# A change to a kernel

A Trainium2 kernel in raw Bass. Each change is traced through the code before it is run; then its result is given, and at the end why.

## The inputs

From the reference program:

~~~python
D_MODEL = 1024
BATCH = 1
SEQ = 256
DEPTH = 1
PLE_DIM = 256
EPS = 1e-6
GDN_HEADS = 8
GDN_DK = 128
GDN_DV = 128
GDN_CONV = 4
GDN_CHUNK = 64
GDN_QK = GDN_HEADS * GDN_DK
GDN_V = GDN_HEADS * GDN_DV
FOX_HEADS = 16
FOX_HD = 64
FOX_W = FOX_HEADS * FOX_HD
FOX_QBLOCK = 128
N_EXPERTS = 64
TOP_K = 8
D_EXPERT = 256
D_SHARED = 256
ROUTED_SCALE = 2.5
MOE_TOKEN_BLOCK = 128
IN_SPLITS = (2 * GDN_QK + GDN_V, GDN_V, GDN_HEADS, GDN_HEADS, 3 * FOX_W, FOX_HEADS, 2 * D_MODEL)
D_IN = 2 * GDN_QK + 2 * GDN_V + 2 * GDN_HEADS + 3 * FOX_W + FOX_HEADS + 2 * D_MODEL
kernel_name = 'hybrid_gdn_fox_moe_block'
_drawn_inputs = setup_inputs
def setup_inputs(seed: int = 0) -> dict:
    key = jax.random.key(seed)
    ks = jax.random.split(key, 32)
    f32 = jnp.float32
    L = DEPTH
    def nrm(k, shape, fan_in):
        return jax.random.normal(k, shape, f32) * (fan_in ** -0.5)
    def gain(k, shape):
        return 1.0 + 0.05 * jax.random.normal(k, shape, f32)
    dt = jnp.exp(jax.random.uniform(ks[5], (L, GDN_HEADS), f32, math.log(1e-3), math.log(0.1)))
    return {
        'x': jax.random.normal(ks[0], (BATCH, SEQ, D_MODEL), f32),
        'p': jax.random.normal(ks[1], (DEPTH, BATCH, SEQ, PLE_DIM), f32),
        'norm_mix': gain(ks[2], (L, D_MODEL)),
        'w_in': nrm(ks[3], (L, D_MODEL, D_IN), D_MODEL),
        'conv_w': nrm(ks[4], (L, GDN_CONV, 2 * GDN_QK + GDN_V), GDN_CONV),
        'a_log': jnp.log(jax.random.uniform(ks[6], (L, GDN_HEADS), f32, 1.0, 16.0)),
        'dt_bias': dt + jnp.log(-jnp.expm1(-dt)),
        'gdn_norm': gain(ks[7], (L, GDN_DV)),
        'fox_f_bias': 3.0 + 0.5 * jax.random.normal(ks[8], (L, FOX_HEADS), f32),
        'q_norm': gain(ks[9], (L, FOX_HD)),
        'k_norm': gain(ks[10], (L, FOX_HD)),
        'w_branch_gdn': nrm(ks[11], (L, GDN_V, D_MODEL), GDN_V),
        'w_branch_fox': nrm(ks[12], (L, FOX_W, D_MODEL), FOX_W),
        'w_out': nrm(ks[13], (L, D_MODEL, D_MODEL), D_MODEL),
        'norm_ffn': gain(ks[14], (L, D_MODEL)),
        'w_router': nrm(ks[15], (L, D_MODEL, N_EXPERTS), D_MODEL),
        'router_bias': 0.01 * jax.random.normal(ks[16], (L, N_EXPERTS), f32),
        'we_gate': nrm(ks[17], (L, N_EXPERTS, D_MODEL, D_EXPERT), D_MODEL),
        'we_up': nrm(ks[18], (L, N_EXPERTS, D_MODEL, D_EXPERT), D_MODEL),
        'we_down': nrm(ks[19], (L, N_EXPERTS, D_EXPERT, D_MODEL), D_EXPERT),
        'ws_gate': nrm(ks[20], (L, D_MODEL, D_SHARED), D_MODEL),
        'ws_up': nrm(ks[21], (L, D_MODEL, D_SHARED), D_MODEL),
        'ws_down': nrm(ks[22], (L, D_SHARED, D_MODEL), D_SHARED),
        'w_ple': nrm(ks[23], (L, PLE_DIM, D_MODEL), PLE_DIM),
        'ple_norm': gain(ks[24], (L, D_MODEL)),
        'ple_gate_norm': gain(ks[25], (L, D_MODEL)),
        'w_ple_gate': nrm(ks[26], (L, D_MODEL, D_MODEL), D_MODEL),
    }
def setup_inputs(seed=0):
    import zlib
    import numpy as np
    out = dict(_drawn_inputs(seed))
    spreads = {}
    factors = {'ple_norm': 3.012, 'ple_gate_norm': 7.603}
    for name, (base, spread) in spreads.items():
        noise = np.random.default_rng([zlib.crc32(name.encode()), seed]).standard_normal(out[name].shape)
        drawn = base * np.exp(spread * noise) if base else spread * noise
        out[name] = jnp.asarray(drawn.astype(out[name].dtype))
    for name, factor in factors.items():
        out[name] = (out[name] * factor).astype(out[name].dtype)
    return out
~~~

## The kernel

This version passes the check below. Parts that the changes do not touch are left out, as marked.

~~~python
from contextlib import ExitStack
import concourse.bass as bass
from concourse import mybir
P = 128
F32 = mybir.dt.float32
BF16 = mybir.dt.bfloat16
ALU = mybir.AluOpType
ACT = mybir.ActivationFunctionType
AX = mybir.AxisListType
S, D = 256, 1024
NT = S // P
KC = D // P
# ... lines 13 to 16 left out
EPS = 1e-6
# ... lines 18 to 52 left out
def bank_fills():
    f = ["ncols", "xT.0.0", "xT.0.1", "xT.1.0", "xT.1.1"]
# ... lines 55 to 94 left out
    opened, turn, at = [0] * 8, {}, {}
# ... lines 96 to 99 left out
        at[name] = (b, opened[b])
        opened[b] += 1
    return at, opened
def program(nc, x, p, norm_mix, w_in, conv_w, a_log, dt_bias, gdn_norm, fox_f_bias, q_norm, k_norm,
            w_branch_gdn, w_branch_fox, w_out, norm_ffn, w_router, router_bias, we_gate, we_up, we_down,
            ws_gate, ws_up, ws_down, w_ple, ple_norm, ple_gate_norm, w_ple_gate, out):
    ctx = ExitStack()
    with ctx:
        def sb(name, shape, dt=F32):
            return ctx.enter_context(nc.sbuf_tensor(name, shape, dt))
        def sem(name):
            return ctx.enter_context(nc.semaphore(name))
        bank = [ctx.enter_context(nc.psum_tensor(f"bank{i}", [P, 512], F32)) for i in range(8)]
        h = sb("h", [P, NT, D])
        actT = sb("actT", [P, KC, S])
        ident = sb("ident", [P, P])
        masks = sb("masks", [P, 4 * P])
        ones, tri, stri, negm = (masks[:, P * i:P * i + P] for i in range(4))
        nhalf = sb("nhalf", [P, 32])
        cols = sb("cols", [P, P])
        bias3 = sb("bias3", [P, 32])
        nega = sb("nega", [P, GH])
        rbias = sb("rbias", [P, NE])
        NX = NE + LOOKAHEAD
        posx = sb("posx", [P, NT, NX])
        gparts = sb("gparts", [P, NT, NX, 3], BF16)
        iota = sb("iota", [P, CAP])
        onehot = sb("onehot", [P, NT * 2 * CAP], BF16)
        own_gate = sb("own_gate", [P, 12])
        gpart = sb("gpart", [P, 12])
        identb = sb("identb", [P, P], BF16)
        pick = sb("pick", [48, 16], BF16)
        gb3 = sb("gb3", [P, 2, 3, 16], BF16)
        cf3 = sb("cf3", [P, NT, 3, 16], BF16)
        passes = sb("passes", [P, 3], mybir.dt.int32)
        gslot = sb("gslot", [P, 1])
        wsm = sb("wsm", [P, KC, 32])
        wrt = sb("wrt", [P, KC, NE])
        stat_used = [0]
        stat = sb("stat", [P, 1000])
        def stats(n):
            lo = stat_used[0]
            stat_used[0] += n
            assert stat_used[0] <= 1000
            return stat[:, lo:lo + n]
        A_WORDS = 45056
        arena = sb("arena", [P, A_WORDS])
        def at(lo, n):
            assert lo + n <= A_WORDS
            return arena[:, lo:lo + n]
        wring = [at(i * KC * WT, KC * WT).rearrange("p (c n) -> p c n", c=KC) for i in range(A_SLOTS)]
        R1 = A_SLOTS * KC * WT
        R2, RZ, RF = R1 + 6144, R1 + 12288, R1 + 14336
        TDT = RF + 6144
        TLT, TMT, TX, TV, TPB = (TDT + 2048 * i for i in range(1, 6))
        def prob(lo, n=16):
            return at(lo, n * P).rearrange("p (b t) -> p b t", b=n)
        qkvT = prob(R1, 48).rearrange("p (c n) t -> p c (n t)", n=NT)
        qk = at(R2, 4096).rearrange("p (n c) -> p n c", n=NT)
        vbeta = prob(R2 + 4096)
        zs = at(RZ, 2048).rearrange("p (n c) -> p n c", n=NT)
# ... lines 161 to 167 stand in the diff
        xblk = at(TPB + BLK * BLK, BLK * BLK)[0:NR, :]
        vblk = at(TMT, BLK * BLK)[0:NR, :]
        rank1 = at(TMT + BLK * BLK, 256)[0:NR, :]
        p5 = at(TMT, 2 * GH * BLK).rearrange("p (b t) -> p b t", b=2 * GH)
        p6 = at(TMT + 2 * GH * BLK, 2 * GH * 2 * BLK).rearrange("p (b t) -> p b t", b=2 * GH)
        lbox, xbox, vbox = (nc.dram_tensor(q, (NB, 2 * GH, BLK, BLK), F32, kind="Internal").ap() for q in ("lbox", "xbox", "vbox"))
        kbe = prob(TLT, 8)
        s1 = prob(TLT + 1024, 8)
        qgT, wTn = prob(TX, 8), prob(TX + 1024, 8)
        u0, u1 = prob(TPB, 8), prob(TPB + 1024, 8)
        oa = at(TMT, 2048).rearrange("p (n c) -> p n c", n=NT)
        oT = at(R2 + 4096, 2048).rearrange("p (c t) -> p c t", c=KC)
        merge = at(R2, 4096).rearrange("p (n c) -> p n c", n=NT)
        foxT = at(R1, 4096).rearrange("p (c t) -> p c t", c=16)
        scores = [at(RF + 384 * i, 384) for i in range(4)]
        probsT = [at(RF + 3072 + 384 * i, 384) for i in range(2)]
        cbm = at(TDT, 6144).rearrange("p (f k) -> p f k", f=FH)
        ofT = at(TX, 2048).rearrange("p (c t) -> p c t", c=KC)
        mix = at(R1 + 4096, 2048).rearrange("p (n c) -> p n c", n=NT)
        mixf = at(TDT, 2048).rearrange("p (n c) -> p n c", n=NT)
        mixT = at(36864, 2048).rearrange("p (c t) -> p c t", c=KC)
        pair_at = [24576, 12288, 0]
        ering = [at(lo, PAIR_WORDS) for lo in pair_at]
        gu_in = [r[:, 0:4 * EW].rearrange("p (m e w) -> p m e w", m=2, e=2) for r in ering]
        d_in = [r[:, 4 * EW:6 * EW].rearrange("p (e w) -> p e w", e=2) for r in ering]
        D0, D1, D2 = (lo + 4 * EW for lo in pair_at)
        B0 = 3 * PAIR_WORDS
        hparts = at(B0, 3072).bitcast(BF16).rearrange("p (k n c) -> p k n c", k=3, n=NT)
        ngain = at(B0 + 2048, D)
        e_t = at(B0 + 3072, 2048).rearrange("p (n c) -> p n c", n=NT)
        xg = at(B0 + 5120, D).rearrange("p (c s) -> p c s", c=KC)
        y = at(B0 + 6144, D)
        wple = at(B0 + 5120, 2048).rearrange("p (c d) -> p c d", c=2)
        p_t = at(B0 + 7168, 512).rearrange("p (n c) -> p n c", n=NT)
        pT = at(B0 + 7680, 512).rearrange("p (c t) -> p c t", c=2)
        hid, sil = at(B0 + 7168, 256), at(B0 + 7424, 256)
        hidT = at(B0 + 7680, 256).rearrange("p (c t) -> p c t", c=2)
        spare = actT[:, :, :].rearrange("p c t -> p (c t)")
        spreads = sb("spreads", [P, SLOTS * P], BF16)
        spread = [spreads[:, P * i:P * i + P] for i in range(SLOTS)]
        spread_last = spare[:, 256:256 + P]
        yhigh, ymid = masks[:, :].bitcast(BF16), wrt[:, :, :].rearrange("p c n -> p (c n)").bitcast(BF16)
        ylow = [at(B0 + 7936, 256).bitcast(BF16), wsm[:, :, :].rearrange("p c n -> p (c n)").bitcast(BF16)]
        yparts = [[yhigh[:, WT * j:WT * j + WT], ymid[:, WT * j:WT * j + WT], ylow[j]] for j in range(2)]
        hn = at(D0, 2048).rearrange("p (n c) -> p n c", n=NT)
        plen, ejunk = at(D0 + 2048, D), at(D0 + 3072, 512)
        sgw = at(D1, EW).rearrange("p (c f) -> p c f", c=KC)
        suw = h[:, :, :].rearrange("p n c -> p (n c)").rearrange("p (c f) -> p c f", c=KC)
        sdw = h[:, :, :].rearrange("p n c -> p (n c)").rearrange("p (c d) -> p c d", c=2)
        shid = [actT[:, 0:2, n * P:n * P + P] for n in range(NT)]
        shidT = [actT[:, 2:4, n * P:n * P + P] for n in range(NT)]
        wpg = [at(pair_at[2] + i * HC * D, HC * D).rearrange("p (c n) -> p c n", c=HC) for i in range(2)]
        gt = at(D2, 2048).rearrange("p (n c) -> p n c", n=NT)
        GC = KC // 2
        GBLOCKS = ((0, 0, 0, WT), (0, 1, WT, D), (1, 1, WT, D), (1, 0, 0, S), (1, 0, S, WT))
# ... lines 223 to 232 left out
        wdif = [at(lo, HC * WT).rearrange("p (c n) -> p c n", c=HC) for lo in (R1, R1, TV, TPB, R1 + 2048)]
# ... lines 234 to 237 left out
        x_loaded = [sem(f"x_loaded{n}") for n in range(NT)]
# ... lines 239 to 242 left out
        consts = sem("consts")
# ... lines 244 to 249 left out
        sumsq = sem("sumsq")
        rinv_made = sem("rinv_made")
        xn_ready = sem("xn_ready")
# ... lines 253 to 337 left out
        ss_x = [stats(NT) for _ in range(3)]
        rinv_x = [stats(NT) for _ in range(3)]
# ... lines 340 to 378 left out
        def _(sp):
            for n in range(NT):
                sp.dma_start(h[:, n, :], x[0, n * P:n * P + P, :]).then_inc(x_loaded[n], 16)
# ... lines 382 to 504 left out
            load_first_down(1, 0, d_loaded[1])
            def load_pairs(lo, hi):
                with sp.Fori(lo, hi) as k:
                    for s in range(SLOTS):
                        load_pair(s, bass.ds(k * 6 + (6 + 2 * s), 2), k * SLOTS + (s + 1))
            load_pairs(0, 2)
            load_pair(0, slice(18, 20), 7)
            sp.wait_ge(sup_filled, NT)
            sp.dma_start(sdw, ws_down[0].rearrange("(q c) d -> q c d", c=2)).then_inc(sdw_loaded, 16)
            for s in range(1, SLOTS):
                load_pair(s, slice(18 + 2 * s, 20 + 2 * s), s + 7)
            load_pairs(3, PAIRS // SLOTS - 1)
            for i in range(PAIRS // SLOTS * SLOTS, PAIRS):
                load_pair(i % SLOTS, slice(2 * i, 2 * i + 2), i - SLOTS + 1, i == PAIRS - 1)
            sp.wait_ge(passes_ready, 1)
            np_sp = sp.value_load(passes[0:1, 0:1], min_val=1, max_val=P // CAP)
            with sp.If(np_sp > 1):
                with sp.Fori(1, np_sp) as r:
                    with sp.Fori(0, PAIRS // SLOTS) as k:
                        for s in range(SLOTS):
                            load_pair(s, bass.ds(k * 6 + 2 * s, 2), r * PAIRS + k * SLOTS + (s - 1))
                    for i in range(PAIRS // SLOTS * SLOTS, PAIRS):
                        load_pair(i % SLOTS, slice(2 * i, 2 * i + 2), r * PAIRS + (i - 1), i == PAIRS - 1)
            sp.wait_ge(pgu_filled, sp.value_load(passes[0:1, 2:3], min_val=PAIRS - 2, max_val=PAIRS * (P // CAP) - 2))
            for j in range(2):
                sp.dma_start(wpg[j], w_ple_gate[0].rearrange("(c q) n -> q c n", q=P)[:, HC * j:HC * j + HC, :]).then_inc(wpg_loaded[j], 16)
            for i, (n, _, lo, hi) in enumerate(GBLOCKS):
                sp.wait_ge(out_ready, i + 1)
                sp.dma_start(out[0, n * P:(n + 1) * P, lo:hi], gt[:, n, lo:hi]).then_inc(out_stored, 16)
            sp.wait_ge(out_stored, 16 * len(GBLOCKS))
        @block.gpsimd
        def _(pool):
            g = nc.gpsimd
            steps = [0]
            def seq(ins):
                steps[0] += 1
                ins.then_inc(pool_step, 1)
                pool.wait_ge(pool_step, steps[0])
            def select(t, src, op, fill, base, pattern, mult):
                return g.affine_select(out=t, in_=src, compare_op=op, fill=fill, base=base, pattern=pattern, channel_multiplier=mult)
            g.memset(ident[:, :], 0.0).then_inc(pool_step, 1)
            g.memset(ones[:, :], 1.0).then_inc(pool_step, 1)
            g.memset(nhalf[:, :], -0.5).then_inc(pool_step, 1)
            g.memset(bias3[:, 8:16], 0.0).then_inc(pool_step, 1)
            g.memset(negm[:, :], 0.0).then_inc(pool_step, 1)
            steps[0] = 5
            pool.wait_ge(pool_step, 5)
            select(ident[:, :], ident[:, :], ALU.not_equal, 1.0, 0, [[-1, P]], 1).then_inc(consts, 1)
            g.iota(iota[:, :], [[1, CAP]], base=0, channel_multiplier=0, allow_small_or_imprecise_dtypes=True).then_inc(consts, 1)
            og = own_gate[:, :].rearrange("p (b k) -> p b k", b=4)
            seq(select(og, ones[:, 0:12].rearrange("p (b k) -> p b k", b=4), ALU.is_ge, 0.0, 0, [[-CAP, 4], [0, 3]], 1))
            select(og, og, ALU.is_ge, 0.0, CAP - 1, [[CAP, 4], [0, 3]], -1).then_inc(gate_mask, 1)
            pool.wait_ge(consts, 1)
            def roots(k):
                for n in range(NT):
# ... lines 560 to 566 stand in the diff
            select(negm[:, :], negm[:, :], ALU.is_ge, MASKED, 0, [[-1, P]], 1).then_inc(consts, 1)
            seq(g.memset(pick[:, :], 0.0))
            for k in range(3):
                ins = select(pick[:, :], pick[:, :], ALU.not_equal, 1.0, -16 * k, [[-1, 16]], 1)
                if k < 2:
                    seq(ins)
            ins.then_inc(pick_made, 1)
            g.memset(xi[:, :, :], 0.0).then_inc(zeroed, 1)
            g.memset(vi[:, :, :], 0.0).then_inc(zeroed, 1)
            wait_filled(pool, "xT.1.1")
            seq(g.memset(xblk, 0.0))
            g.memset(xblk[:, 0:BLK * BLK:BLK + 1], 1.0).then_inc(zeroed, 1)
            for i, (j, n) in enumerate(TQ_ORDER):
                pool.wait_ge(qkss, i + 1)
                v = qk_ri[:, n, 4 * j:4 * j + 4]
                seq(g.tensor_scalar(v, qk_ss[:, n, 4 * j:4 * j + 4], 1.0, EPS, ALU.mult, ALU.add))
                ins = g.tensor_tensor(v, v, nhalf[:, 0:4], ALU.pow)
                if j < 2:
                    seq(ins)
                    ins = g.tensor_scalar(v, v, DK ** -0.5, 0.0, ALU.mult, ALU.add)
                ins.then_inc(qkrinv, 1)
            for n in range(NT):
                pool.wait_ge(fss, n + 1)
                seq(g.tensor_scalar(f_ri[:, n, :], f_ss[:, n, :], 1.0 / FD, EPS, ALU.mult, ALU.add))
                g.tensor_tensor(f_ri[:, n, :], f_ri[:, n, :], nhalf[:, :], ALU.pow).then_inc(frinv, 1)
            pool.wait_ge(oss, 1)
            pool.wait_ge(qkrinv, 8)
            oss3, ori3 = (q.rearrange("p (n h) -> p n h", n=NT) for q in (o_ss, o_ri))
            seq(g.tensor_tensor(ori3, oss3, rq, ALU.mult))
            seq(g.tensor_tensor(ori3, ori3, rq, ALU.mult))
            seq(g.tensor_scalar(o_ri, o_ri, 1.0 / DK, EPS, ALU.mult, ALU.add))
            seq(g.tensor_tensor(o_ri, o_ri, nhalf[:, 0:16], ALU.pow))
            g.tensor_tensor(ori3, ori3, rq, ALU.mult).then_inc(orinv, 1)
            roots(1)
            for n in range(NT):
                pool.wait_ge(ess, 2 * n + 2)
                seq(g.tensor_tensor(e_ri[:, n:n + 1], e_ss[:, 2 * n:2 * n + 1], e_ss[:, 2 * n + 1:2 * n + 2], ALU.add))
                seq(g.tensor_scalar(e_ri[:, n:n + 1], e_ri[:, n:n + 1], 1.0 / D, EPS, ALU.mult, ALU.add))
                g.tensor_tensor(e_ri[:, n:n + 1], e_ri[:, n:n + 1], nhalf[:, 0:1], ALU.pow).then_inc(erinv, 1)
            roots(2)
        @block.scalar
        def _(act):
            a = nc.scalar
            steps = [0]
            def seq(ins):
                steps[0] += 1
                ins.then_inc(act_step, 1)
                act.wait_ge(act_step, steps[0])
            def squares(k, src, junk, ready=None):
                for n in range(NT):
                    if ready is None:
                        act.wait_ge(x_loaded[n], 16)
                    else:
                        act.wait_ge(h_ready, ready[n])
                    a.activation(junk[:, n, :], src[:, n, :], ACT.Square, accum_out=ss_x[k][:, n:n + 1]).then_inc(sumsq, 1)
            def drain(name, dst, func=ACT.Copy, cols_used=512, **kw):
                wait_filled(act, name)
# ... lines 624 to 630 stand in the diff
            for c in range(4):
                ins = a.activation(actT[:, 4 + c, P:S], ps("xT.1.1")[:, c * P:c * P + P], ACT.Copy, scale=dve_cols[:, c:c + 1])
            ins.then_inc(drained[place["xT.1.1"][0]], 1)
            drain("smallT", narrowT, cols_used=S)
            act.wait_ge(logs_ready, 1)
            seq(a.activation(t_s, t_s, ACT.Exp, scale=-1.0))
            a.activation(l_s, t_s, ACT.Ln, bias=1.0).then_inc(soft, 1)
            a.activation(beta, u_s[:, :, 8:16], ACT.Exp, scale=-1.0).then_inc(soft, 1)
            a.activation(nega[:, :], nega[:, :], ACT.Exp).then_inc(soft, 1)
            def turned(i):
                j, n = TQ_ORDER[i]
                nm = f"tq.{n}.{j}"
                if n == 1 or j > 1:
                    wait_filled(act, nm)
                    a.activation(qk[:, n, WT * j:WT * j + WT], ps(nm)[:, :], ACT.Copy).then_inc(tq_copied, 1)
                if i > 3:
                    act.wait_ge(qkss, i - 3)
                drain(nm, sq[i % 4], ACT.Square)
            for c in range(12):
                if c > 3:
                    turned(c - 4)
                wait_drained(act, f"qkv.{c}")
                v = qkvT[:, 2 * c:2 * c + 2, :]
                a.activation(v, v, ACT.Silu).then_inc(conv_done, 1)
                if c == 8:
                    act.wait_ge(gstat, 1)
                    a.activation(eg_s, gb[:, 0:16], ACT.Exp).then_inc(geg, 1)
                    a.activation(et_s, gtail, ACT.Exp).then_inc(geg, 1)
                    for j in range(4):
                        act.wait_ge(d_ready, j + 1)
                        a.activation(dT[:, 4 * j:4 * j + 4, :], dT[:, 4 * j:4 * j + 4, :], ACT.Exp).then_inc(dexp_ready, 1)
            for j in range(6):
                for n in range(NT):
                    drain(f"fox.{j}.{n}", fox[:, n, WT * j:WT * j + WT])
            def halves(name, dst, lo, scale):
                wait_filled(act, name)
                for q in (0, 2 * BLK):
                    rows_ = slice(q + lo, q + lo + BLK)
                    ins = a.activation(dst(rows_, q), ps(name)[rows_, :].rearrange("p (b t) -> p b t", b=2 * GH), ACT.Copy, scale=scale)
                ins.then_inc(drained[place[name][0]], 1)
            def keep(p, i):
                act.wait_ge(half_filled, 3 * p + i + 1)
                a.activation((m1, m5)[i][p], ps(f"{PAIRED[p]}.{'AC'[i]}")[:, :], ACT.Copy).then_inc(kept, 1)
            def activate(p, func, n, j):
                name, v = PAIRED[p], result(p, n, j)
                if (n, j) == (0, 0):
                    drain(f"{name}.A", v, func)
                    return
                if n * j:
                    act.wait_ge(c11_made, p + 1)
                else:
                    wait_drained(act, f"{name}.{'C' if j else 'D'}")
                a.activation(v, v, func).then_inc(activated, 1)
            halves("P5", lambda rows_, q: p5[rows_, :, :], BLK, 1.0)
# ... lines 685 to 770 left out
            squares(1, h, hn, (2, 4))
# ... lines 772 to 774 left out
            def first_part(n):
                act.wait_ge(xn_ready, NT + 2 * n + 2)
# ... lines 777 to 831 left out
            def finish(r):
# ... lines 833 to 839 left out
                for n in range(NT):
                    act.wait_ge(hsum_left, n + 1)
                    act.wait_ge(hsum_right, n + 1)
                    a.activation(hn[:, n, :], hsum[:, n, :], ACT.Square, accum_out=ss_x[2][:, n:n + 1]).then_inc(sumsq, 1)
# ... lines 844 to 846 left out
                act.wait_ge(rinv_made, 3 * NT)
                for i, (n, _, lo, hi) in enumerate(GBLOCKS):
                    act.wait_ge(gjoined, (1, 3, 5, 6, 7)[i])
                    a.activation(gt[:, n, lo:hi], gt[:, n, lo:hi], ACT.Sigmoid, scale=rinv_x[2][:, n:n + 1]).then_inc(sg_ready, 1)
# ... lines 851 to 858 left out
        def _(pe):
            t = nc.tensor
            def open_bank(name):
                b, turn = place[name]
                if turn > 0:
                    pe.wait_ge(drained[b], turn)
                return bank[b]
            def close(ins, name):
                ins.then_inc(filled[place[name][0]], 1)
            def transposes(name, srcs, rows_in=P):
                o = open_bank(name)
                for i, v in enumerate(srcs):
                    w = v.shape[1]
                    ins = t.transpose(o[0:w, i * P:i * P + rows_in], v, ident[0:rows_in, 0:rows_in])
                close(ins, name)
            def part_transposes(name, srcs):
                o = open_bank(name)[0:48, 0:P].bitcast(BF16)
                for i, v in enumerate(srcs):
                    ins = t.transpose(o[:, i * P:i * P + P], v.rearrange("p k b -> p (k b)"), identb[:, :])
                close(ins, name)
            def project(name, w, n, lhs=actT):
                o = open_bank(name)
                for c in range(KC):
                    ins = t.matmul(o[:, :], lhs[:, c, n * P:n * P + P], w[:, c, :], start=(c == 0), stop=(c == KC - 1))
                close(ins, name)
            def weights(k):
                pe.wait_ge(w_loaded[k % A_SLOTS], 16 * (k // A_SLOTS + 1))
                return wring[k % A_SLOTS]
            def half_product(o, lhs, rhs, fresh, chunks=range(HC)):
                for c in chunks:
                    ins = t.matmul(o[:, :], lhs[:, c, :], rhs[:, c, :], start=fresh and c == 0, stop=c == HC - 1, skip_group_check=not fresh)
                return ins
            def product(p, k):
                name, l = PAIRED[p], LEFT[p]
                a00, a01, _, a11 = token_blocks(l)
                b00, b01, b10, b11 = halves_of(p)
                if k == 1:
                    weights(W_PAIRED + 2 * p)
                    half_product(open_bank(f"{name}.A"), a00, b00, True).then_inc(half_filled, 1)
                if k == 5:
                    pe.wait_ge(s_made, 4 * l + 1)
                    pe.wait_ge(t_made, 4 * p + 1)
                    half_product(open_bank(f"{name}.C"), tok[l][0], wdif[p], True).then_inc(half_filled, 1)
                if k == 2:
                    pe.wait_ge(kept, 2 * p + 1)
                    close(half_product(ps(f"{name}.A"), a01, b10, False), f"{name}.A")
                if k == 6:
                    pe.wait_ge(s_made, 4 * l + 3)
                    pe.wait_ge(t_made, 4 * p + 3)
                    half_product(open_bank(f"{name}.B"), tok[l][2], b00, True).then_inc(half_filled, 1)
                if k == 3:
                    pe.wait_ge(s_made, 4 * l + 4)
                    pe.wait_ge(kept, 2 * p + 2)
                    weights(W_PAIRED + 2 * p + 1)
                    close(half_product(ps(f"{name}.C"), tok[l][3], b11, False), f"{name}.C")
                if k == 7:
                    pe.wait_ge(t_made, 4 * p + 2)
                    pe.wait_ge(u_made, p + 1)
                    close(half_product(ps(f"{name}.B"), tok[l][1], b01, False), f"{name}.B")
                if k == 4:
                    pe.wait_ge(t_made, 4 * p + 4)
                    close(half_product(open_bank(f"{name}.D"), a11, wdif[p], True), f"{name}.D")
            pe.wait_ge(consts, 1)
            pe.wait_ge(nmix_loaded, 16)
            transposes("ncols", [nrows], 8)
            for _ in range(16):
                t.transpose(bank[7][:, 0:P], ident[:, :], ident[:, :])
# ... lines 926 to 932 stand in the diff
                transposes(name, [qkvT[:, c, n * P:n * P + P] for c in range(4 * j, 4 * j + 4)])
            def spread_rows(name):
                kind, j = name.split(".")
                row = gT3 if kind == "gb" else bT3
                pe.wait_ge(pick_made, 1)
                wait_drained(pe, f"{kind}T")
                o = open_bank(name)
                for i in range(4):
                    ins = t.matmul(o[:, i * P:i * P + P], bc(pick[:, 4 * int(j) + i], 1, P), row, start=True, stop=True)
                close(ins, name)
            def problems(name, lhs, rhs, hs=range(4)):
                o = open_bank(name)
                for i, b in enumerate(hs):
                    ins = t.matmul(o[:, i * P:i * P + P], lhs(b), rhs(b), start=True, stop=True)
                close(ins, name)
            def qTb(b):
                return qkvT[:, b % GH, b // GH * P:b // GH * P + P]
            def kTb(b):
                return qkvT[:, GH + b % GH, b // GH * P:b // GH * P + P]
            def key_products(name):
                kind, j = name.split(".")
                problems(name, kTb, kTb if kind == "kk" else qTb, range(4 * int(j), 4 * int(j) + 4))
            def beside(name):
                kind = name.split(".")[0]
                if kind == "tq":
                    convolved(name)
                elif kind == "bb":
                    spread_rows(name)
                elif kind == "bbT":
                    pe.wait_ge(bk_split, 1)
                    part_transposes("bbT", [gb3[:, 1]])
                else:
                    key_products(name)
            def small_columns():
                wait_drained(pe, "smallT")
                pe.wait_ge(folds_made, 1)
                o = open_bank("small")
                for n in range(NT):
                    ins = t.matmul(o[:, 32 * n:32 * n + 32], narrowT[:, n * P:n * P + P], fold32[:, :], start=True, stop=True)
                close(ins, "small")
            for c2 in range(12):
                if c2 == 0:
                    pe.wait_ge(first_loaded, 16)
                    w = wring[0]
                else:
                    w = weights(W_QKV + c2 // 2)
                o = open_bank(f"qkv.{c2}")
                for i in range(2):
                    col = (2 * c2 + i) % 4 * P
                    for c in range(KC):
                        if c2 + i == 0 and c % 4 == 0:
                            for n in range(NT):
                                wait_drained(pe, f"xT.{n}.{c // 4}")
                        ins = t.matmul(o[:, i * S:i * S + S], w[:, c, col:col + P], actT[:, c, :], start=(c == 0), stop=(c == KC - 1))
                    if (c2, i) == (1, 0):
# ... lines 988 to 992 left out
                if c2 == 0:
                    pe.wait_ge(small_loaded, 32)
                    o = open_bank("smallT")
# ... lines 996 to 1000 left out
                if c2 == 2:
                    pe.wait_ge(logs_ready, 2)
                    pe.wait_ge(consts, 6)
                    o = open_bank("cum")
# ... lines 1005 to 1026 left out
            def corner32(name, lhs, rhs):
                o = open_bank(name)
# ... lines 1029 to 1033 left out
            def corner64(name, lhs, rhs, out):
                o = open_bank(name)
# ... lines 1036 to 1069 left out
            def two(name, terms, hs):
                o = open_bank(name)
# ... lines 1072 to 1085 left out
            def key_decays(*js):
                wait_drained(pe, "cT")
                for j in js:
                    o = open_bank(f"cb.{j}")
# ... lines 1090 to 1119 left out
            def products(g):
                o = [open_bank(f"s.{2 * g + i}") for i in range(2)]
# ... lines 1122 to 1134 left out
            def first_chunks():
                a00, _, _, _ = token_blocks(LEFT[YF_])
                weights(W_PAIRED + 2 * YF_)
                half_product(open_bank("yf.A"), a00, halves_of(YF_)[0], True, (0, 1))
            products(0)
            products(1)
            for g in range(8):
# ... lines 1142 to 1155 left out
                o = open_bank(name)
# ... lines 1157 to 1173 left out
            def embedding(n, j):
                o = open_bank(f"e.{n}.{j}")
# ... lines 1176 to 1194 left out
            def normed_columns(n):
                for j in range(2):
                    pe.wait_ge(xn_ready, NT + 2 * n + j + 1)
# ... lines 1198 to 1207 left out
            o = open_bank("routerT")
# ... lines 1209 to 1225 left out
            def shared_columns(n):
                for c in range(2):
                    ins = t.transpose(bank[6][:, n * DE + c * P:n * DE + c * P + P], shid[n][:, c, :], ident[:, :])
# ... lines 1229 to 1235 left out
            open_bank("sg")
# ... lines 1237 to 1239 left out
            o = open_bank("router")
# ... lines 1241 to 1247 left out
            o = open_bank("rank")
# ... lines 1249 to 1289 left out
            def pair(s, prev, before, turn, e2, splits, opening=False, last_up=None):
# ... lines 1291 to 1323 left out
                for c in range(2):
                    ins = t.transpose(bank[7][:, c * P:c * P + P], hid[:, c * P:c * P + P], ident[:, :])
# ... lines 1326 to 1387 left out
            def finish(r):
# ... lines 1389 to 1396 left out
                for j in range(2):
                    for n in range(NT):
                        pe.wait_ge((hsum_left, hsum_right)[j], n + 1)
                        for c in range(4):
                            ins = t.transpose(bank[2 * n + j][:, c * P:c * P + P], hsum[:, n, (4 * j + c) * P:(4 * j + c + 1) * P], ident[:, :])
                        ins.then_inc(hidT_filled, 1)
                pe.wait_ge(wpg_loaded[0], 16)
                def gate_product(o, lhs, rhs, fresh=True):
                    for c in range(GC):
                        ins = t.matmul(o, lhs[:, c, :], rhs[:, c, :], start=fresh and c == 0, stop=c == GC - 1, skip_group_check=not fresh)
                    ins.then_inc(pg_filled, 1)
                pe.wait_ge(hT_first, 1)
                gate_product(bank[4][:, :], actT[:, 0:GC, 0:P], gb00)
                pe.wait_ge(hT_ready, 1)
                pe.wait_ge(wpg_loaded[1], 16)
                gate_product(bank[5][:, :], actT[:, GC:KC, 0:P], gb10)
                pe.wait_ge(gtok_made, 1)
                pe.wait_ge(gdif_made, 1)
                gate_product(bank[6][:, :], gtok[0], gdif)
                pe.wait_ge(gtok_made, 3)
                pe.wait_ge(gdif_made, 2)
                gate_product(bank[7][:, :], gtok[2], gb00)
                pe.wait_ge(gtok_made, 4)
                pe.wait_ge(gkept, 2)
                gate_product(bank[6][:, :], gtok[3], gb11, False)
                pe.wait_ge(gdif_made, 3)
                pe.wait_ge(gjoined, 2)
                gate_product(bank[7][:, :], gtok[1], gb01, False)
                pe.wait_ge(gdif_made, 4)
                pe.wait_ge(hT_ready, 2 * NT - 1)
                for half in range(2):
                    gate_product(bank[half][:, 0:S], actT[:, GC:KC, P:S], gdif[:, :, half * S:half * S + S])
            with pe.If(np_pe < 2):
                finish(1)
            with pe.Else():
                with pe.Fori(1, np_pe) as r:
                    pe.wait_ge(y_ready[1], r * PAIRS)
                    pe.wait_ge(phidT_ready, r * PAIRS)
                    pe.wait_ge(place_ready, r * PAIRS)
                    gather(r * PAIRS + 1)
                    places(slice(0, 2))
                    first_pair(r)
                    triples(r)
                    last_pair(r)
                finish(np_pe)
        @block.vector
        def _(dve):
            v = nc.vector
            steps = [0]
            def step(ins):
                steps[0] += 1
                ins.then_inc(dve_step, 1)
                return steps[0]
            def seq(ins):
                dve.wait_ge(dve_step, step(ins))
            def close(ins, name):
                ins.then_inc(drained[place[name][0]], 1)
            def blocks4(name, n=4):
# ... lines 1455 to 1464 stand in the diff
                wait_filled(dve, nm)
                close(v.tensor_tensor(actT[:, 4 * j:4 * j + 4, n * P:n * P + P], blocks4(nm), bc(cols[:, R_NMIX + 4 * j:R_NMIX + 4 * j + 4], 2, P), ALU.mult), nm)
            wait_filled(dve, "cols")
            seq(v.tensor_copy(cols[:, 0:R_ALL], ps("cols")[:, 0:R_ALL]))
            close(v.tensor_scalar(cols[:, R_QN:R_QN + 1], cols[:, R_QN:R_QN + 1], FD ** -0.5, None, ALU.mult), "cols")
            wait_drained(dve, "cols")
            def split(q, done):
                g2, r2 = gb[:, 16 * q:16 * q + 16], gb_rest[:, 16 * q:16 * q + 16]
                seq(v.tensor_copy(gb3[:, q, 0, :], g2))
                seq(v.tensor_tensor(r2, g2, gb3[:, q, 0, :], ALU.subtract))
                seq(v.tensor_copy(gb3[:, q, 1, :], r2))
                v.tensor_tensor(gb3[:, q, 2, :], r2, gb3[:, q, 1, :], ALU.subtract).then_inc(done, 1)
            def square_sum(i):
                j, n = TQ_ORDER[i]
                wait_drained(dve, f"tq.{n}.{j}")
                v.tensor_reduce(qk_ss[:, n, 4 * j:4 * j + 4], sq[i % 4].rearrange("p (a b) -> p a b", a=4), AX.X, ALU.add).then_inc(qkss, 1)
            for fold, k in ((fold32, 32), (fold64, NE)):
                v.tensor_reduce(fold[:, :], ident[:, :].rearrange("p (b j) -> p j b", j=k), AX.X, ALU.add).then_inc(folds_made, 1)
            for c2 in range(12):
                nm = f"qkv.{c2}"
                wait_filled(dve, nm)
                for s in range(4):
                    for i in range(2):
                        ct = 2 * c2 + i
                        wcol = cols[:, R_CONV + 24 * (3 - s) + ct:R_CONV + 24 * (3 - s) + ct + 1]
                        src = ps(nm)[:, i * S:i * S + S - s]
                        dst = qkvT[:, ct, s:S]
                        if s == 0:
                            k = step(v.tensor_scalar(dst, src, wcol, None, ALU.mult))
                        else:
                            dve.wait_ge(dve_step, k - 1 + i if s == 1 else k - 1)
                            ins = v.scalar_tensor_tensor(out=dst, in0=src, scalar=wcol, in1=dst, op0=ALU.mult, op1=ALU.add)
                            if s == 3 and i == 1:
                                close(ins, nm)
                            else:
                                k = step(ins)
                if c2 == 0:
                    dve.wait_ge(bias_loaded, 48)
                    dve.wait_ge(consts, 1)
                    wait_filled(dve, "small")
                    close(v.tensor_tensor(u_s, ps("small")[:, 0:64].rearrange("p (n c) -> p n c", n=NT), bc(bias3[:, :], 1, NT), ALU.add), "small")
                    wait_drained(dve, "small")
                    seq(v.tensor_scalar(t_s, u_s, -1.0, None, ALU.mult))
                    v.tensor_tensor(t_s, t_s, u_s, ALU.max).then_inc(logs_ready, 1)
                if c2 == 1:
                    dve.wait_ge(soft, 3)
                    seq(v.tensor_scalar(t_s[:, :, 0:8], u_s[:, :, 0:8], 0.0, None, ALU.max))
                    seq(v.tensor_tensor(t_s[:, :, 0:8], t_s[:, :, 0:8], l_s[:, :, 0:8], ALU.add))
                    seq(v.tensor_scalar(nega[:, :], nega[:, :], -1.0, None, ALU.mult))
                    seq(v.tensor_tensor(la[:, :, 0:8], t_s[:, :, 0:8], bc(nega[:, :], 1, NT), ALU.mult))
                    seq(v.tensor_scalar(t_s[:, :, 16:32], u_s[:, :, 16:32], 0.0, None, ALU.min))
                    v.tensor_tensor(la[:, :, 8:24], t_s[:, :, 16:32], l_s[:, :, 16:32], ALU.subtract).then_inc(logs_ready, 1)
                    seq(v.tensor_scalar(beta, beta, 1.0, None, ALU.add))
                    seq(v.reciprocal(beta, beta))
                if c2 == 2:
# ... lines 1520 to 1547 left out
                if c2 == 9:
                    dve.wait_ge(consts, 6)
# ... lines 1550 to 1661 left out
            for n in range(NT):
                for half in range(2):
# ... lines 1664 to 1666 left out
                    seq(v.tensor_tensor(at(TPB, 1024), src, src, ALU.mult))
                    ins = v.tensor_reduce(f_ss[:, n, 16 * half:16 * half + 16], at(TPB, 1024).rearrange("p (a b) -> p a b", a=16), AX.X, ALU.add)
# ... lines 1669 to 1704 left out
            for n in range(NT):
# ... lines 1706 to 1709 left out
                seq(v.tensor_tensor(at(TPB, 1024), oa[:, n, :], oa[:, n, :], ALU.mult))
                ins = v.tensor_reduce(o_ss[:, 8 * n:8 * n + 8], at(TPB, 1024).rearrange("p (a b) -> p a b", a=8), AX.X, ALU.add)
# ... lines 1712 to 1864 left out
            def normed(n):
                dve.wait_ge(rinv_made, NT + n + 1)
                for j in range(2):
                    cs_ = slice(HC * j, HC * j + HC)
                    v.scalar_tensor_tensor(out=hn[:, n, WT * j:WT * j + WT].rearrange("p (c q) -> p c q", c=HC),
                                           in0=h[:, n, :].rearrange("p (q c) -> p c q", c=KC)[:, cs_, :], scalar=rinv_x[1][:, n:n + 1],
                                           in1=ngain.rearrange("p (q c) -> p c q", c=KC)[:, cs_, :], op0=ALU.mult, op1=ALU.mult).then_inc(xn_ready, 1)
# ... lines 1872 to 1885 left out
            def rest_of_parts(n):
                dve.wait_ge(first_parts, n + 1)
                dve.wait_ge(xn_ready, 3 * NT)
# ... lines 1889 to 1916 left out
            seq(v.tensor_scalar(posx[:, :, NE:NX], posx[:, :, 0:LOOKAHEAD], -float(CAP), None, ALU.add))
# ... lines 1918 to 1939 left out
            seq(v.tensor_scalar(q, m, float(CAP), 1.0, ALU.is_gt, ALU.add))
            for k in range(2, P // CAP):
                seq(v.scalar_tensor_tensor(out=q, in0=m, scalar=float(CAP * k), in1=q, op0=ALU.is_gt, op1=ALU.add))
            seq(v.tensor_copy(passes[:, 0:1], q))
            seq(v.tensor_scalar(passes[:, 1:2], q, float(PAIRS // 2), None, ALU.mult))
            v.tensor_scalar(passes[:, 2:3], q, float(PAIRS), -2.0, ALU.mult, ALU.add).then_inc(passes_ready, 1)
# ... lines 1946 to 2077 left out
            with dve.Else():
                steps[0] = so_far
                with dve.Fori(1, np_dve) as r:
                    dve.wait_ge(onehot_ready, r * PAIRS + 2)
                    v.tensor_scalar(iota[:, :], iota[:, :], float(CAP), None, ALU.add).then_inc(iota_moved, 1)
# ... lines 2083 to 2104 left out
~~~

## The check

Each version is built for the chip and then run in the instruction-level simulator with its race detector on. The run must end, and the outputs must be finite and agree with the reference within bounds. A version can fail by a data race, a semaphore race, a deadlock, NaN or inf, wrong values, a read of memory that it has not written, or a refusal by the build. The simulator fills memory that was never written with NaN and refuses most reads of bytes that still belong to an earlier tile. The race detector takes semaphore waits and drains, with what follows from them, as order. Queue order serves between TensorE's matmuls and transposes, except in the row-tile case below; on another engine it does not order a compute instruction's write after an earlier compute instruction's read, whatever the distance. It also counts as data races, when nothing orders them, two engines on one PSUM bank and 32-partition quadrant, reads included; two matmuls from different row tiles of one tiling mode into one bank and quadrant; and two Pool instructions in which different Q7 cores both read or both write the same 16 partitions, the cores being counted from each operand's start partition. A wait on an engine's compute instruction covers its earlier compute instructions. Most reads of SBUF or PSUM bytes last written under another tensor's name are refused, padding included.

## Change 1, to the kernel above

~~~diff
--- before.py
+++ after.py
@@ -161,7 +161,8 @@
         fox = at(RF, 6144).rearrange("p (n c) -> p n c", n=NT)
         dT, lT, xi, vi = (prob(t) for t in (TDT, TLT, TX, TV))
         rows, nrows = at(TMT, P), at(TMT + P, P)[0:8, :]
-        xn = at(TPB, 2048).rearrange("p (n c) -> p n c", n=NT)
+        xjunk = at(TPB, 2048).rearrange("p (n c) -> p n c", n=NT)
+        xdiag = [at(TMT + 2 * P + P * n, P) for n in range(NT)]
         sq = [at(RZ + WT * i, WT) for i in range(4)]
         NR = NB * 2 * GH
         lblk = at(TPB, BLK * BLK)[0:NR, :]
@@ -560,7 +561,9 @@
                     pool.wait_ge(sumsq, NT * k + n + 1)
                     seq(g.tensor_scalar(rinv_x[k][:, n:n + 1], ss_x[k][:, n:n + 1], 1.0 / D, EPS, ALU.mult, ALU.add))
                     g.tensor_tensor(rinv_x[k][:, n:n + 1], rinv_x[k][:, n:n + 1], nhalf[:, 0:1], ALU.pow).then_inc(rinv_made, 1)
-            roots(0)
+            for n in range(NT):
+                pool.wait_ge(sumsq, n + 1)
+                g.tensor_scalar(rinv_x[0][:, n:n + 1], ss_x[0][:, n:n + 1], D * EPS, -0.5, ALU.add, ALU.pow).then_inc(rinv_made, 1)
             g.tensor_copy(identb[:, :], ident[:, :]).then_inc(consts, 1)
             select(tri[:, :], ones[:, :], ALU.is_ge, 0.0, 0, [[1, P]], -1).then_inc(consts, 1)
             select(stri[:, :], ones[:, :], ALU.is_gt, 0.0, 0, [[1, P]], -1).then_inc(consts, 1)
@@ -624,7 +627,7 @@
                 a.activation(dst, ps(name)[:, 0:cols_used] if len(dst.shape) == 2 else
                              ps(name)[:, 0:cols_used].rearrange("p (a b) -> p a b", a=dst.shape[1]), func, **kw).then_inc(drained[place[name][0]], 1)
             act.dma_start(nrows, norm_mix.rearrange("a (c q) -> (a c) q", q=P)).then_inc(nmix_loaded, 16)
-            squares(0, h, xn)
+            squares(0, h, xjunk)
             dve_cols = cols[:, R_NMIX + 4:R_NMIX + 8]
             wait_drained(act, "ncols")
             wait_filled(act, "xT.1.1")
@@ -926,7 +929,10 @@
             for n in range(NT):
                 pe.wait_ge(xn_ready, n + 1)
                 for j in range(2):
-                    transposes(f"xT.{n}.{j}", [xn[:, n, P * c:P * c + P] for c in range(4 * j, 4 * j + 4)])
+                    o = open_bank(f"xT.{n}.{j}")
+                    for i in range(4):
+                        ins = t.matmul(o[:, i * P:i * P + P], h[:, n, (4 * j + i) * P:(4 * j + i + 1) * P], xdiag[n], start=True, stop=True)
+                    close(ins, f"xT.{n}.{j}")
             def convolved(name):
                 n, j = (int(i) for i in name.split(".")[1:])
                 pe.wait_ge(conv_done, 2 * j + 2)
@@ -1455,10 +1461,10 @@
                 return ps(name)[:, 0:n * P].rearrange("p (a b) -> p a b", a=n)
             wait_filled(dve, "ncols")
             close(v.tensor_copy(cols[:, R_NMIX:R_NMIX + 8], ps("ncols")[:, 0:8]), "ncols")
-            for n in range(NT):
-                dve.wait_ge(x_loaded[n], 16)
+            dve.wait_ge(consts, 1)
+            for n in range(NT):
                 dve.wait_ge(rinv_made, n + 1)
-                v.tensor_scalar(xn[:, n, :], h[:, n, :], rinv_x[0][:, n:n + 1], None, ALU.mult).then_inc(xn_ready, 1)
+                v.tensor_scalar(xdiag[n], ident[:, :], rinv_x[0][:, n:n + 1], float(D) ** 0.5, ALU.mult, ALU.mult).then_inc(xn_ready, 1)
             wait_drained(dve, "ncols")
             for n, j in ((0, 0), (1, 0), (0, 1)):
                 nm = f"xT.{n}.{j}"
~~~

### Trace

1. The diff, hunk by hunk.
- Views: `xn` (arena, TPB, 2048 words) is renamed `xjunk`. New `xdiag[0..1]` sit at TMT+256..383 and TMT+384..511, fp32.
- Pool: `roots(0)` becomes one `tensor_scalar` per n (add, then pow) into `rinv_x[0]`, with `sumsq` waited and `rinv_made` incremented.
- ACT: the junk output of `squares(0, ...)` goes to `xjunk`, same words.
- PE: the `xT.n.j` transposes of `xn` become matmuls of `h` against `xdiag[n]` into the same banks.
- DVE: the `x_loaded` waits go, `consts` ≥ 1 is added, and `xdiag[n]` is written instead of `xn`, with the same `xn_ready` increments.

2. The arithmetic. Before, rinv = (ss/D + EPS)^-0.5. Now Pool gives (ss + D·EPS)^-0.5, with D·EPS = 1.024e-3. DVE multiplies by `float(D) ** 0.5` = 32. Since (ss + D·EPS)^-0.5 · D^0.5 = (ss/D + EPS)^-0.5, the two agree. `xdiag[n]` is `ident` times a per-partition scalar, so row t holds the factor of token t on its diagonal and zero elsewhere.

3. The matmul's orientation. The Trainium skill states that a matmul computes lhsT.T @ rhs. Here lhsT = `h[:, n, (4 * j + i) * P:...]`, [128 tokens, 128 channels], and rhs = `xdiag[n]`, [128 tokens, 128 tokens]. So out[channel, t] = h[t, channel]·r[t], which is what the transpose of `xn` held. The column block `i * P` is the same, and i = 0..3 fills 512 fp32, exactly one bank. The norm gain is still applied in the drains (DVE for three banks, ACT for `xT.1.1`). Off-diagonal terms are finite times zero, so no NaN enters. One nonzero fp32 product per output leaves only rounding differences.

4. Written bits. Each of the four matmuls has `start=True`, which clears the bits of the whole bank. Does the second spoil the first? Only bits are cleared, not data, and no later matmul accumulates into these columns; each block is one complete product. Any `start=True` overwrites anyway. Data survives for the drains.

5. Does PE read `h` before its DMA has landed? PE has no `x_loaded` wait, and DVE's was removed. For n = 0: PE waits `xn_ready` ≥ 1, incremented by DVE's write of `xdiag[0]`; DVE waited `rinv_made` ≥ 1; Pool incremented it after `sumsq` ≥ 1; ACT incremented that after `act.wait_ge(x_loaded[n], 16)`. For n = 1 the counts are all 2, with `x_loaded[1]`. Each semaphore has one incrementing engine here, so the chain covers both loads. Later DVE reads of `h` inherit the same chain.

6. `ident` as read by DVE. `dve.wait_ge(consts, 1)` stands ahead of the loop. The first `consts` increment is on the `select` that finishes `ident`; the second is on `iota`, issued after it on the same engine. A count of 1 therefore implies `ident` is done. Can this deadlock? Pool reaches that `select` after its five memsets, waiting on nobody else, so no cycle arises.

7. The Pool chain. The two `seq` calls per n vanish with `roots(0)`; `steps` is a Python counter, so later `pool_step` targets stay consistent. The removed waits protected only the in-place second pass over `rinv_x[0]`, which no longer exists. Each new instruction reads one column of `ss_x[0]` and writes one distinct column of `rinv_x[0]`; partitions start at 0, so each core keeps its own 16. The following `tensor_copy(identb, ident)` is covered by `pool.wait_ge(consts, 1)`, which precedes.

8. Is the Pool operand form legal? `tensor_scalar` with two immediates already runs on Pool (`ALU.mult, ALU.add`), and `ALU.pow` already runs there through `tensor_tensor`. The combination of pow with an immediate is new; the Trainium skill does not say whether it is refused. All operands are fp32 in SBUF, so the PSUM ban is not touched. ss plus a positive constant is positive, so no NaN from the power.

9. Overlap of `xdiag`. `rows` takes TMT..TMT+127, and `nrows` TMT+128..255, ending where `xdiag[0]` begins. `xi`, `vi` (TX, TV) and `xjunk` (TPB) lie outside TMT..TMT+2047. `vblk`, `p5` and `oa` also cover these words, but belong to later phases; the writes of `vblk` and `oa` are left out. For DVE the wait on `cols` comes soon after, and for ACT and Pool `wait_filled(..., "xT.1.1")`; the latter covers the last PE read of `xdiag[1]`. Some views' placements are in lines left out and cannot be checked. All are one tensor name, `arena`.

10. `xjunk` against later writers. Pool's `memset(xblk, 0.0)` overlaps TPB+1024 onward. It follows `wait_filled(pool, "xT.1.1")`, and Pool itself has waited for `sumsq` 2, so ACT's junk writes are finished. PE no longer reads this range. The former write-after-write between ACT junk and DVE `xn` is gone.

11. New reader of `h` against later writers. The new PE reads of `h` end with `xT.1.1`. Later writes of `h` come after the projections, whose fills complete behind these matmuls in TensorE's program order. That line is left out, but any later wait on a PE fill covers the earlier reads.

12. DVE and PE on `xdiag`: separate words for n = 0 and 1, each written once before its `xn_ready` increment and read after the matching wait. The `tensor_scalar` takes a [P,1] fp32 pointer and an immediate, both starting at partition 0. The PE operands span 128 partitions, so there is one row tile. Bank reuse still goes through `open_bank`, and `close` increments `filled` on the last matmul, as `transposes` did.

13. Other uses of `rinv_x[0]` or `xn`: none printed apart from those changed; `rinv_x[1]` and `rinv_x[2]` keep the full `roots`. The missing sqrt(D) in `rinv_x[0]` is supplied at its only printed reader.

14. Weighing. No printed step yields a fault. The riskiest access is PE's direct read of `h` without its own load wait, closed by `pe.wait_ge(xn_ready, n + 1)` through ACT's `x_loaded[n]` wait. What remains is the pow-with-immediate form on Pool and unseen views in TMT. The forecast is a pass.

Verdict before the run: it passes the check (chance of passing: 88 in 100).

### Result

The version was refused by the build.

~~~text
AssertionError: tensor_scalar on nc.gpsimd: op0=add and op1=pow must each be one of bypass, add, subtract, mult, max, min, is_equal, is_gt, is_ge, is_le, is_lt, the Pool engine's TENSOR_SCALAR op set (neuron-cc: NCC_IXCG966 "Instruction engine check failed (Pool)"; a bit-vector op pair is a Vector-engine-only form there, NCC_IBIR766). not_equal and the bit-vector ops run on nc.vector.tensor_scalar; divide, pow, mod and abs_max on neither engine's tensor_scalar
  line 2108, in kernel: program(nc, *args, res)
  line 536, in program: @block.gpsimd
  line 566, in _: g.tensor_scalar(rinv_x[0][:, n:n + 1], ss_x[0][:, n:n + 1], D * EPS, -0.5, ALU.add, ALU.pow).then_inc(rinv_made, 1)
~~~

## Trying a fix

The message names line 566, in the change's loop that replaced `roots(0)`: `op0=add` is in the Pool engine's TENSOR_SCALAR set, `op1=pow` is not. The change set this off by folding both passes into one `g.tensor_scalar` with `ALU.add, ALU.pow`. Step 8 marked the form as new, but the forecast weighed it as legal. The other printed Pool `tensor_scalar` calls pair only mult and add, so none repeats the slip. A repair can take the power by the `g.tensor_tensor` form with `nhalf`, which the passing kernel uses, and put `D * EPS` on the sum first. The second pass reads what the first wrote, so `seq` must stand between them. DVE's `tensor_scalar` refuses pow as well, and calling `roots(0)` would apply `1.0 / D` while DVE still multiplies by 32.

~~~diff
--- before.py
+++ after.py
@@ -564,5 +564,6 @@
             for n in range(NT):
                 pool.wait_ge(sumsq, n + 1)
-                g.tensor_scalar(rinv_x[0][:, n:n + 1], ss_x[0][:, n:n + 1], D * EPS, -0.5, ALU.add, ALU.pow).then_inc(rinv_made, 1)
+                seq(g.tensor_scalar(rinv_x[0][:, n:n + 1], ss_x[0][:, n:n + 1], 1.0, D * EPS, ALU.mult, ALU.add))
+                g.tensor_tensor(rinv_x[0][:, n:n + 1], rinv_x[0][:, n:n + 1], nhalf[:, 0:1], ALU.pow).then_inc(rinv_made, 1)
             g.tensor_copy(identb[:, :], ident[:, :]).then_inc(consts, 1)
             select(tri[:, :], ones[:, :], ALU.is_ge, 0.0, 0, [[1, P]], -1).then_inc(consts, 1)
~~~

Both Pool forms already build in the passing kernel, and `rinv_made` still rises once per n, on the final write. The two `seq` calls raise `steps` and `pool_step` alike. The factor stays (ss + 1.024e-3)^-0.5, so 32 on DVE restores the old value. The build stopped early, so a second fault may have been hidden: an unseen view over `xdiag` in TMT, or a race on `h`. The printed waits cover the known accesses, so a pass is likely. Chance of passing: 86 in 100.

The patched version passed the check.

The pass confirms that the build takes the two Pool forms and that the fault was the only one the check finds; it was not run on a chip. It cures the fault. It gives up the change's single Pool instruction per n and brings back one `seq` wait per n, which the in-place second pass needs. `D * EPS`, DVE's factor of 32 and the direct matmuls of `h` stay.

## Why change 1 failed

The rule comes from the build's message: each op of a `tensor_scalar` on `nc.gpsimd` must be in the Pool engine's set for that instruction, whatever its other instructions accept. Before the change, `roots` kept to it: the scale and the EPS add went through `tensor_scalar`, and the power through `g.tensor_tensor` against a tensor filled with -0.5.

On a chip. The build refuses this version, so no program exists and nothing reaches a chip.

The trace in hindsight. Step 8 went wrong. It saw that "The combination of pow with an immediate is new", and step 14 still left it as a remainder under a forecast of a pass. It reasoned that `tensor_scalar` runs on Pool and that `ALU.pow` runs there through `tensor_tensor`, and so took an op allowed in one instruction as likely allowed in another. The printed code argued against that. Each printed Pool power, in `roots` and in the `v`, `f_ri`, `o_ri` and `e_ri` chains, is a `tensor_tensor` with `nhalf`, and in each of them a `seq` wait stands between the add and the power. In the `v` chain, whose scale is 1.0, one `tensor_scalar` with add and pow would have spared that wait; the other chains would also have had to move their scale elsewhere.

Step 14 ranked the `h` read as riskiest; steps 3 and 5 on it hold, and the patched version keeps that read. The arithmetic of step 2 is right. Step 7 miscounts: `roots` has one `seq` call per n, not two, so `roots(0)` makes two in all; its conclusion that the counter stays consistent is not affected.

To carry over. When a change puts an op into a Pool `tensor_scalar`, by fusing two instructions or otherwise, check each op against that instruction's own op set: `pow` working in Pool's `tensor_tensor` does not make it legal in `tensor_scalar`, and a kernel that keeps a constant tensor just for the power hints at this.
